# A change to a kernel

A Trainium2 kernel in raw Bass. Each change is traced through the code before it is run; then its result is given, and at the end why.

## The inputs

From the reference program:

~~~python
D_MODEL = 1024
BATCH = 1
SEQ = 512
DEPTH = 1
CHUNK = 64
GROUP_W = 512
N_GROUPS = 3
D_MIX = N_GROUPS * GROUP_W
H_A = 4
DH_A = GROUP_W // H_A
CONV_K = 4
POOL_WINDOWS = (2, 4, 8, 16)
N_POOL = len(POOL_WINDOWS)
DC_B = GROUP_W // N_POOL
H_C = 4
DH_C = GROUP_W // H_C
N_MEM = 256
EPS = 1e-6
_SIZES = (2 * GROUP_W, GROUP_W, GROUP_W, GROUP_W, 2 * H_A, GROUP_W, GROUP_W, GROUP_W, GROUP_W)
N_IN = sum(_SIZES)
_OFFS = tuple(int(v) for v in np.cumsum(_SIZES)[:-1])
SG_CHUNK = 128
SG_WIDTH = D_MODEL
SG_GROUPS = 8
SG_GROUP_DIM = SG_WIDTH // SG_GROUPS
GLA_HEADS = 4
GLA_KEY_DIM = D_MODEL // 2
GLA_VAL_DIM = D_MODEL
GLA_HEAD_K = GLA_KEY_DIM // GLA_HEADS
GLA_HEAD_V = GLA_VAL_DIM // GLA_HEADS
GLA_GATE_RANK = 16
GLA_GATE_TEMP = 16.0
GLA_CHUNK = 64
D_FF = 4 * D_MODEL
LN_EPS = 1e-5
DEEPNORM_ALPHA = (2.0 * DEPTH) ** 0.25
DEEPNORM_BETA = (8.0 * DEPTH) ** -0.25
D_IN = sum(SPLITS)
SPLIT_POINTS = [int(s) for s in np.cumsum(SPLITS)[:-1]]
def setup_inputs(seed=0):
    out = dict(first_inputs(seed))
    for name, value in second_inputs(seed + 1).items():
        if name != "x":
            out[name + "_2"] = value
    return out
def setup_inputs(seed=0):
    import zlib
    import numpy as np
    out = dict(_drawn_inputs(seed))
    spreads = {}
    factors = {'conv_b': 8.0,
     'mem_norm_g': 8.0,
     'b_in_2': 6.169,
     'sg_ln_g_2': 53.465,
     'sg_ln_b_2': 200.0,
     'sg_b_s_2': 6.223,
     'gla_w_gate2_2': 3.219,
     'gla_b_gate_2': 7.963,
     'gla_norm_g_2': 6.806,
     'ln1_b_2': 2.818,
     'ln2_b_2': 2.738,
     'pool_scale': 2.736,
     'mlstm_norm_g': 2.744}
    for name, (base, spread) in spreads.items():
        noise = np.random.default_rng([zlib.crc32(name.encode()), seed]).standard_normal(out[name].shape)
        drawn = base * np.exp(spread * noise) if base else spread * noise
        out[name] = __import__('jax').numpy.asarray(drawn.astype(out[name].dtype))
    for name, factor in factors.items():
        out[name] = (out[name] * factor).astype(out[name].dtype)
    return out
~~~

## The kernel

This version passes the check below. Parts that the changes do not touch are left out, as marked.

~~~python
import numpy as np
P = 128
S = 512
D = 1024
TT = S // P
KC = D // P
NMEM = 256
MT = NMEM // P
H = 4
GW = 512
RMS_EPS = 1e-6
LN_EPS = 1e-5
SCALE = float(P) ** -0.5
ALPHA = 2.0 ** 0.25
TEMP = 16
# ... lines 16 to 20 left out
K1 = 1024
# ... lines 22 to 37 left out
PAIRS = 8
P1, P5, P6, P2, P7, P3, P4 = range(7)
FF1_PRODUCTS = 7 * (PAIRS - 1)
# ... lines 41 to 77 left out
def two_blocks(nc, a, out, x1_spill, m_spill, s_spill):
# ... lines 79 to 96 left out
    def at(name, shape, offset, dt=f32):
        return nc.alloc_sbuf_tensor_at(name, shape, dt, offset=offset)
# ... lines 99 to 103 left out
    RAW = [place(f"w_raw{i}", [P, 2048]) for i in range(2)]
    WH = [place(f"w_hi{i}", [P, 2048], f32r) for i in range(2)]
    WL = [place(f"w_lo{i}", [P, 2048], f32r) for i in range(2)]
    XS = top[0]
    top[0] += 32 * K1
    TURNED = top[0]
    TH = place("act_t_hi", [P, KC, S], f32r)
    TL = place("act_t_lo", [P, KC, S], f32r)
    A = top[0]
# ... lines 113 to 124 left out
    SSQ = place("mean_squares", [P, 16])
    RST = place("rstd", [P, 16])
# ... lines 127 to 239 left out
    STATE = at("gla_state", [P, H, 256], A + 80 * K1)
    OJ = at("gla_o", [P, D], A + 84 * K1)
    L1G = at("ln1_g_all", [P, D], A + 72 * K1)
    F1 = at("ff_hidden", [P, 8, 2048], A + 16 * K1)
# ... lines 244 to 257 stand in the diff
    C1, C5, CU = [at(f"ff1_part{i}", [P, 512], XS + 2 * K1 * i) for i in range(3)]
    UPH = [at(f"w_ff1_hi{i}", [P, 4, 256], o, f32r) for i, o in
           enumerate((base + 16 * K1, base + 20 * K1, base + 24 * K1, base + 28 * K1, A + 80 * K1))]
    UPL = [at(f"w_ff1_lo{i}", [P, 4, 256], o, f32r) for i, o in
# ... lines 262 to 265 left out
    MH = [WH[0], at("w_hi3", [P, 2048], XS, f32r), WH[1]]
    ML_ = [WL[0], at("w_lo3", [P, 2048], XS + 8 * K1, f32r), WL[1]]
    MRAW = [at("w_raw2", [P, 2048], TURNED), RAW[0], RAW[1], at("w_raw3", [P, 2048], TURNED + 8 * K1)]
# ... lines 269 to 276 left out
    C_NORM, C_MEMN, C_CW, C_CB, C_MN, C_PS = 0, 8, 16, 48, 56, 60
# ... lines 278 to 282 left out
    with ctx:
# ... lines 284 to 287 left out
        w_hi, w_lo, w_used = sem("w_hi_done"), sem("w_lo_done"), sem("w_block_used")
# ... lines 289 to 291 left out
        own_lo = sem("w_lo_of_first_ff1_block")
# ... lines 293 to 296 left out
        w2_loaded, w2_hi, w2_lo = sem("w_ff1_block1_loaded"), sem("w_ff1_block1_hi"), sem("w_ff1_block1_lo")
        up_sum, up_hi, up_lo = sem("w_ff1_sums"), sem("w_ff1_hi"), sem("w_ff1_lo")
        h1_hi, h1_lo, left_sum, left_hi_done, left_lo_done = (sem(s) for s in ("h1_t_hi", "h1_t_lo", "h1_sums", "h1_sums_hi", "h1_sums_lo"))
        ff1_product, part_copied, parts_added, last_relu = (sem("ff1_" + s) for s in
# ... lines 301 to 304 left out
        bank_free = [sem(f"bank_free{b}") for b in range(8)]
# ... lines 306 to 341 left out
        turn, uses, block_done = {}, [0] * 8, {}
# ... lines 343 to 346 left out
        def free(ins, key):
            ins.then_inc(bank_free[turn[key][0]], 1)
        def drained(eng, key):
            b, u = turn[key]
            eng.wait_ge(bank_free[b], u + 1)
# ... lines 352 to 360 left out
        def tile_of(j):
            return slice(j * P, j * P + P)
        ff1_0 = first["ff1"]
        HI_0, LO_0 = len(blocks), len(blocks) - 1
# ... lines 365 to 458 left out
        wo2_done = {}
# ... lines 460 to 465 left out
        def wo2_left_of(i):
            if i in (P5, P6):
                return OSUM[:, :, :]
            return m_quadrant(*{P1: (0, 0), P2: (0, 1), P3: (0, 1), P7: (0, 0), P4: (1, 1)}[i])
        def vo_key(i, t):
            return ("vo", i // 7, VO_FIRST.get(i % 7, i % 7), t)
        up = a["w_ff1_2"][0].rearrange("(k c p) (q n f) -> q k n p c f", p=P, k=2, n=2, f=256)
        QUAD_IN = {P1: (0, 0), P2: (1, 0), P3: (1, 1)}
        SUM_OF = {P5: 1, P6: 2, P7: 3, P4: 4}
        def up_raw_tile(k, n):
            return RAW[n][:, 1024 * k:1024 * (k + 1)].rearrange("p (c f) -> p c f", c=4)
        def up_place(i):
            return up_raw_tile(*{P1: (0, 0), P5: (0, 1), P6: (0, 1), P2: (1, 0), P7: (0, 0), P3: (1, 1), P4: (1, 0)}[i])
# ... lines 479 to 488 stand in the diff
        def ff1_quadrant(q, m, n):
            return F1[:, q, :].rearrange("p (n t m c) -> p n t m c", n=2, t=2, m=2)[:, n, :, m, :]
        def two(t):
            return t.rearrange("p (t c) -> p t c", t=2)
# ... lines 493 to 500 left out
        def _(pe):
            n_used = [0]
            def take(b, key):
                turn[key] = (b, uses[b])
                if uses[b]:
                    pe.wait_ge(bank_free[b], uses[b])
# ... lines 507 to 514 left out
            def fm_block(n, xh, xl, between=None, chunk_ready=None):
                wh, wlo = weights(n, (WH, WL))
                pe.wait_ge(w_lo, n + 1)
# ... lines 518 to 563 left out
            def fm_block_by_halves(n, name, done, turns):
                wh, wlo = weights(n, (WH, WL))
                pe.wait_ge(w_lo, n + 1)
# ... lines 567 to 588 left out
            def tm_block(n, g, groups, lhs, tiles=TT, between=None):
                wh, wlo = weights(n, (WH, WL))
                by_halves = blocks[n][1] == "vm"
                if not by_halves:
                    pe.wait_ge(w_lo, n + 1)
                for j in range(tiles):
# ... lines 595 to 597 left out
                    for kk in range(4):
                        if by_halves and j == 0 and kk == 0: pe.wait_ge(w0_lo, n + 2)
                        if by_halves and j == 0 and kk == 2: pe.wait_ge(w_lo, n + 1)
# ... lines 601 to 853 left out
            def w_out_products():
                block_w = {n: (WH[slot_of(n)], WL[slot_of(n)]) for n in range(WO, WO + 4)}
                sum_w = {i: (WH[s], WL[s]) for i, s in WO_SLOT.items()}
                pe.wait_ge(w_lo, WO + 1)
                wo_product(0, block_w[WO], 2, begin=True, part=True)
                wo_done[M1] = (vo_first, 8)
                pe.wait_ge(w_lo, WO + 2)
                wo_done[M2] = wo_product(1, block_w[WO + 1], 2, onto=(vo_copied, 7))
                pe.wait_ge(w_lo, WO + 3)
# ... lines 863 to 872 left out
                pe.wait_ge(w_lo, WO + 4)
# ... lines 874 to 881 left out
            def wo2_product(i, between=None):
                wh, wl = (four_chunks(t) for t in wo2_right(i))
                lh, ll = wo2_left(i)
                pe.wait_ge(vo_lo, WO2_SPLITS + WO2_RIGHT.index(i) + 1)
                pe.wait_ge(x_lo, E_WO2 + WO2_LEFT.index(i) + 1)
# ... lines 887 to 931 left out
            for n in range(ff1_0):
# ... lines 933 to 952 left out
                elif n == GATES:
                    fm_block(n, TH, TL, lambda: thin(0, "thin_gates"), lambda k: drained(pe, ("xT", k)))
# ... lines 955 to 963 left out
            slot_before.update({WO + 2: block_done[WO - 1], Q: wo_done[M7], Q + 1: block_done[Q], GATES + 2: vo_done[M2], GATES + 3: vo_done[M3], GATES + 4: vo_done[M7], GATES + 5: vo_done[M4],
                                Q + 2: vo_done[V2_], Q + 3: vo_done[V3], Q + 4: vo_done[V7], Q + 5: vo_done[V4]})
            for i, before in {M1: block_done[GATES - 1], M2: block_done[GATES], M5: block_done[GATES + 1], M3: vo_done[M5],
                              M6: block_done[GATES + 2], M7: vo_done[M6], M4: block_done[GATES + 3],
                              V1: wo_done[M4], V2_: vo_done[V1], V5: block_done[Q + 1], V3: vo_done[V5],
                              V6: block_done[Q + 2], V7: vo_done[V6], V4: block_done[Q + 3]}.items():
                slot_before["vo", i] = before
            def ff1_pair_by_halves(turns):
                pair = weights(ff1_0, (WH, WL)), tuple(t[:, :].rearrange("p (k c) -> p k c", k=KC) for t in (W2H, W2L))
# ... lines 973 to 988 stand in the diff
                                    turn_row("h1T", h1_done, turns[b, t, k])
                            if half:
# ... lines 991 to 997 stand in the diff
                dst = ff1_bank(q, i)
# ... lines 999 to 1007 stand in the diff
                    pe.wait_ge(bank_free[b], uses[b])
                if q > 2:
                    if i == P1: pe.wait_ge(last_relu, q - 2)
                    if i == P5: pe.wait_ge(parts_added, 3 * (q - 2))
                if i == P6: pe.wait_ge(part_copied, 3 * (q - 1) + 1)
                if i == P7: pe.wait_ge(part_copied, 3 * (q - 1) + 3)
                if i == P3: pe.wait_ge(part_copied, 3 * (q - 1) + 2)
                if i == P4: pe.wait_ge(parts_added, 3 * (q - 1) + 2)
                new = i in (P1, P5, P2)
# ... lines 1017 to 1020 left out
                last.then_inc(ff1_product, 1)
# ... lines 1022 to 1041 left out
            def product_ready(p):
                pe.wait_ge(w_lo, LO_0 + p + 1)
# ... lines 1044 to 1060 left out
        def _(act):
# ... lines 1062 to 1066 left out
            def split(n, loads=0, more=0):
                w = blocks[n][2].shape[1] * blocks[n][2].shape[2]
                act.wait_ge(*((vm0_loaded, 16) if n == first["vm"] else (w_loaded[n % 2], loads + 16 * (n // 2 + 1 - (n % 2 == 0 and n > 2)))))
                if n >= 2 and slot_of(n) != 2:
                    s, v = slot_before.get(n, block_done.get(n - 2))
                    act.wait_ge(s, more + v)
                c0 = w // 2 if n in (1, 2, 3, GATES) else 0
                if c0 and n != 1:
                    act.activation(WH[n % 2][:, 0:c0], raw_of(n)[:, 0:c0], ACT.Copy).then_inc(w_half_hi, 1)
                act.activation(WH[slot_of(n)][:, c0:w], raw_of(n)[:, c0:w], ACT.Copy).then_inc(w_hi, 1)
# ... lines 1077 to 1101 left out
            def vo_first_copies():
                act.wait_ge(vo_first, 2)
                for t in range(2):
                    b = bank[VO_BANK[M1] + t]
                    act.activation(V[:, 2 + t, :, 0:P], quarters(b[:, :]), ACT.Copy).then_inc(vo_copied, 1)
                    act.activation(O[:, t, :], b[:, :], ACT.Copy, scale=-1.0).then_inc(vo_copied, 1)
                    act.activation(O[:, 2 + t, :], b[:, :], ACT.Copy, scale=-1.0).then_inc(vo_copied, 1)
# ... lines 1109 to 1134 left out
            def mean_squares(dst, src, c, before=0):
                if before:
                    act.wait_ge(squared, before)
                act.activation(dst, src, ACT.Square, scale=1 / 32, accum_out=SSQ[:, c:c + 1]).then_inc(squared, 1)
# ... lines 1139 to 1143 left out
            def mem_values_scaled():
                for j in range(MT):
                    drained(act, ("tm", first["vm"], j))
                    act.wait_ge(rstd_done, TT + j + 1)
                    act.activation(VM[:, j, :], VM[:, j, :], ACT.Copy, scale=RST[:, j:j + 1]).then_inc(vm_scaled, 1)
# ... lines 1149 to 1198 left out
            def squares_o(j):
                if j:
                    full(act, ("oT", j - 1, 1))
                for h in range(H):
                    b = full(act, ("o2", j, h // 2))
                    act.activation(OJ[:, h * DV:h * DV + DV], b[:, (h % 2) * DV:(h % 2 + 1) * DV], ACT.Square,
                                   scale=1 / 16, accum_out=SSQ[:, 10 + h:11 + h]).then_inc(squared, 1)
# ... lines 1206 to 1213 left out
            def side(n):
# ... lines 1215 to 1268 left out
                if n == GO - 3:
                    act.wait_ge(lv_qk, LAST_LEVEL + 6)
                    act.activation(ETOT[:, :], CUM[:, :].rearrange("p (c t) -> p c t", t=P)[:, :, P - 1], ACT.Exp,
                                   scale=1 / TEMP).then_inc(etot_done, 1)
                    act.activation(EE[:, :], CUM[:, :], ACT.Exp, scale=1 / TEMP).then_inc(qc_exp, 1)
                if n == GO - 2:
                    act.wait_ge(kd_arg, 1)
                    act.activation(EE[:, :], EE[:, :], ACT.Exp, scale=1 / TEMP).then_inc(kd_exp, 1)
# ... lines 1277 to 1288 left out
            def up_hi_of(g):
                q, i = 1 + g // 7, g % 7
                if i in QUAD_IN:
                    k, n = QUAD_IN[i]
                    act.wait_ge(up_raw[k][n], 16 * q)
                else:
                    act.wait_ge(up_sum, 4 * (q - 1) + SUM_OF[i])
                if g >= FF1_SLOTS:
                    act.wait_ge(ff1_product, g - FF1_SLOTS + 1)
                else:
                    act.wait_ge(*(block_done[ff1_0 + 1] if g == 4 else wo2_done[P4 if g < 2 else P7]))
                act.activation(UPH[g % FF1_SLOTS][:, :, :], up_place(i), ACT.Copy).then_inc(up_hi, 1)
            def drain(n):
# ... lines 1302 to 1311 left out
                if name in ("q", "k"):
                    c0 = 4 if name == "k" else 0
                    for key, c in fm:
                        b = full(act, key)
                        act.activation(QK[:, c0 + c, :], b[:, :], ACT.Identity, bias=col(C_CB + c0 + c),
                                       scale=col(C_CW + 24 + c0 + c)).then_inc(conv_first, 1)
# ... lines 1318 to 1358 left out
            def wo2_right_hi(i):
# ... lines 1360 to 1362 left out
                else:
                    act.wait_ge(quad_sum[WO2_QUEUE[r]], 16 * {P5: 1, P6: 2, P4: 3, P7: 1}[i])
# ... lines 1365 to 1370 left out
                if i == P2: act.wait_ge(*block_done[ff1_0 - 2])
                if i == P6: act.wait_ge(*block_done[ff1_0 - 1])
                if i == P7: act.wait_ge(*wo2_done[P1])
                if i == P4: act.wait_ge(*wo2_done[P2])
                act.activation(wo2_right(i)[0][:, :], ORAW[r][:, :], ACT.Copy).then_inc(vo_hi, 1)
            def wo2_left_hi_of(i):
                if i == P1: act.wait_ge(m_ready, 4)
                if i == P2:
                    act.wait_ge(m_ready, KC)
                    act.wait_ge(*block_done[ff1_0 - 1])
                if i in (P5, P6, P3, P7): act.wait_ge(vo_sum, WO2_SUMS + (P5, P6, P3, P7).index(i) + 1)
                if i == P3: act.wait_ge(*wo2_done[P1])
                if i == P4: act.wait_ge(vo_lo, WO2_SPLITS + WO2_RIGHT.index(P7) + 1)
                act.activation(wo2_left(i)[0][:, :, :], wo2_left_of(i), ACT.Copy).then_inc(x_hi, 1)
            def w_out2_operands():
# ... lines 1386 to 1409 stand in the diff
                act.activation(RES[:, j, :], RES[:, j, :], ACT.Identity, bias=NMR[:, j:j + 1],
                               scale=RST[:, j:j + 1]).then_inc(h1_done, 1)
            def h1_rows_hi(j):
                b = full(act, ("h1T", j, 0))
                for c in range(4):
                    ins = act.activation(H1T[:, c, tile_of(j)], b[:, tile_of(c)], ACT.Identity, bias=col(C_L1B + c), scale=col(C_L1G + c))
                free(ins, ("h1T", j, 0))
                for half in range(2):
                    drained(act, ("h1T", j, half))
                    c = slice(4 * half, 4 * half + 4)
                    act.activation(TH[:, c, tile_of(j)], H1T[:, c, tile_of(j)], ACT.Copy).then_inc(h1_hi, 1)
# ... lines 1421 to 1424 left out
            def wo_split(i, before):
# ... lines 1426 to 1428 left out
                act.activation(WH[WO_SLOT[i]][:, :], raw[:, :], ACT.Copy).then_inc(vo_hi, 1)
# ... lines 1430 to 1475 left out
            def mem_chunks_hi(c0, c1, s):
                act.wait_ge(memt_in[s], 16)
                for c in range(c0, c1):
                    act.activation(MEMH[:, c, :], MEMT[:, c, :], ACT.Copy, scale=col(C_MEMN + c)).then_inc(t_hi, 1)
            act.wait_ge(w0_loaded[0], 16)
            act.activation(WH[0][:, 0:512], RAW[0][:, 0:512], ACT.Copy).then_inc(w0_hi, 1)
# ... lines 1482 to 1484 left out
            act.activation(WH[0][:, 512:1024], RAW[0][:, 512:1024], ACT.Copy).then_inc(w_hi, 1)
            mem_chunks_hi(2, 4, 1)
            act.wait_ge(w1_loaded, 16)
            act.activation(WH[1][:, 0:1024], RAW[1][:, 0:1024], ACT.Copy).then_inc(w_half_hi, 1)
            act.wait_ge(w_loaded[0], 16)
            act.activation(WH[0][:, 1024:], RAW[0][:, 1024:], ACT.Copy).then_inc(w0_hi, 1)
# ... lines 1491 to 1514 left out
            def left_sum_hi(dst, src, need):
                act.wait_ge(left_sum, need)
                act.activation(dst, src, ACT.Copy).then_inc(left_hi_done, 1)
# ... lines 1518 to 1523 left out
            def right_hi(p):
                i, s = divmod(p, QUADS)
                if i in (M1, M3, M2):
                    act.wait_ge(quad_raw[s], 16 * (VO_LOADS[s] + 1 + (M1, M3, M2).index(i)))
                else:
                    act.wait_ge(quad_sum[s], 16 * (VO_ADDS[s] + 1 + (M5, M6, M4, M7).index(i)))
                if p == 0: act.wait_ge(ff1_product, FF1_PRODUCTS - 2)
                if p == 1: act.wait_ge(parts_added, 3 * (PAIRS - 1))
                if p == 2: act.wait_ge(ff1_product, FF1_PRODUCTS)
                if p >= 3: slot_left(p)
                act.activation(MH[split_slot(p)][:, :], MRAW[s][:, :], ACT.Copy).then_inc(w_hi, 1)
            def left_hi(p):
                i, s = divmod(p, QUADS)
                if i == M1: act.wait_ge(f1_done, 8 * s + 4)
                if i == M5: act.wait_ge(hidden_diff, s + 1)
                if i == M6: act.wait_ge(hidden_sums, s + 1)
                if i == M3: act.wait_ge(hidden_sums, QUADS + s + 1)
                if i == M7: act.wait_ge(hidden_sums, 2 * QUADS + s + 1)
                if p == 0: act.wait_ge(ff1_product, FF1_PRODUCTS - 5)
                if p == 1: act.wait_ge(ff1_product, FF1_PRODUCTS - 4)
                if p == 2: act.wait_ge(ff1_product, FF1_PRODUCTS)
                if p >= 3: slot_left(p)
                act.activation(MXH[split_slot(p)], left_of(i, s), ACT.Copy).then_inc(x_hi, 1)
            def part_copy(q, i):
                act.wait_ge(ff1_product, 7 * (q - 1) + i + 1)
                if q > 1 and i == P1: act.wait_ge(parts_added, 3 * (q - 1))
                act.activation({P1: C1, P5: C5, P6: CU}[i][:, :], ff1_bank(q, i)[:, :], ACT.Copy).then_inc(part_copied, 1)
            def relu_last(q):
                act.wait_ge(ff1_product, 7 * q)
                act.activation(ff1_quadrant(q, 1, 0), two(ff1_bank(q, P4)[:, :]), ACT.Relu).then_inc(last_relu, 1)
# ... lines 1554 to 1559 left out
                f = ff1_quadrant(q, *((0, 0), (1, 1), (0, 1))[r])
                act.activation(f, f, ACT.Square).then_inc(f1_done, 1)
            def square_last(q):
                act.wait_ge(last_relu, q)
# ... lines 1564 to 1579 stand in the diff
                if i == P4: relu_last(q)
                if g + FF1_SLOTS < FF1_PRODUCTS: up_hi_of(g + FF1_SLOTS)
                if i == P7: relu_sum(q, 0)
                if i == P3:
                    square_sum(q, 0)
                    relu_sum(q, 1)
                if i == P4:
                    square_sum(q, 1)
                if q > 1 and i == P1:
# ... lines 1589 to 1610 left out
        def _(dve):
# ... lines 1612 to 1616 left out
            def lower(dst, src, hi):
                return dve.tensor_tensor(dst, src, hi.bitcast(f32), ALU.subtract)
            def split(n, more=0):
                w = blocks[n][2].shape[1] * blocks[n][2].shape[2]
                c0 = w // 2 if n in (1, 2, 3, GATES) else 0
                if c0 and n != 1:
                    dve.wait_ge(w_half_hi, n)
                    ins = lower(WL[n % 2][:, 0:c0], raw_of(n)[:, 0:c0], WH[n % 2][:, 0:c0])
                    ins.then_inc(w0_lo, 1)
                dve.wait_ge(w_hi, more + (n + 1))
                lower(WL[slot_of(n)][:, c0:w], raw_of(n)[:, c0:w], WH[slot_of(n)][:, c0:w]).then_inc(w_lo, 1)
            def vo_split(i):
# ... lines 1629 to 1631 left out
                if c0:
                    dve.wait_ge(vo_hi, vo_count(i) - 1)
                    lower(lo[:, 0:c0], raw[:, 0:c0], hi[:, 0:c0]).then_inc(vo_lo, 1)
                dve.wait_ge(vo_hi, vo_count(i))
                lower(lo[:, c0:], raw[:, c0:], hi[:, c0:]).then_inc(vo_lo, 1)
# ... lines 1637 to 1657 left out
            def x_t_raw(u, m):
# ... lines 1659 to 1667 left out
                dve.tensor_tensor(XR[u][m][:, :, :], TH[:, :, c].bitcast(f32), TL[:, :, c].bitcast(f32), ALU.add).then_inc(xr_done, 1)
            def vo_left_lo_of(i):
                dve.wait_ge(vo_left_hi, vo_left_count(i))
                hi, lo = vo_left_slot(i)
                lower(lo[:, :, :], vo_sum_of(i), hi[:, :, :]).then_inc(vo_left_lo, 1)
            def vo_fold(i):
                u, m = divmod(i, 7)
                for t in range(2):
# ... lines 1676 to 1680 left out
                    if m in VO_FIRST:
# ... lines 1682 to 1685 left out
                        if t: dve.wait_ge(vo_added, 10 * u + 2 * list(VO_FIRST).index(m))
# ... lines 1687 to 2084 left out
            def x_chunks_lo(n):
                for c in TURN_X[n]:
                    dve.wait_ge(t_hi, KC + c + 1)
                    free(dve.scalar_tensor_tensor(TL[:, c, :], bank[4 + c % 4][:, :], col(C_NORM + c),
                                                  TH[:, c, :].bitcast(f32), ALU.mult, ALU.subtract), ("xT", c))
            def side(n):
# ... lines 2091 to 2094 left out
                if n in (2, first["u"]):
# ... lines 2096 to 2098 left out
                    lower(w, THIN_RAW[:, :, :].unsqueeze(2).to_broadcast(w.shape), THIN_W[i][:, :, :, 0:THIN]).then_inc(thin_lo, 1)
# ... lines 2100 to 2105 left out
                if n == LOW:
                    r = slice(4 * THIN, 6 * THIN)
                    dve.wait_ge(gate2_hi, 1)
                    lower(WG2S[r, :], WG2[r, :], WG2S[r, :]).then_inc(gate2_lo, 1)
# ... lines 2110 to 2187 left out
                if n == ff1_0 - 1: add_branches(4, 6)
            def rows_lo(name, j, t0):
                for i in range(2):
                    dve.wait_ge(t_hi, t0 + 2 * j + i + 1)
                    free(lower(TL[:, 4 * i:4 * i + 4, tile_of(j)], quarters(bank[2 + i][:, :]),
                               TH[:, 4 * i:4 * i + 4, tile_of(j)]), (name, j, i))
            def h1_right_chunks(j):
                b = full(dve, ("h1T", j, 1))
                for c in range(4):
# ... lines 2197 to 2208 stand in the diff
                if half == (1 if j < 2 else 0):
                    link(ins)
                    mean_var(j).then_inc(ln_var, 1)
            def h1_times_g(j):
                if j == 0: dve.wait_ge(ln_in, 16)
                full(dve, ("h1T", j, 1))
                dve.tensor_tensor(RES[:, j, :], RES[:, j, :], L1G[:, :], ALU.mult).then_inc(h1_done, 1)
            def up_sums(g):
                q, i = 1 + g // 7, g % 7
                b11, b12, b21, b22 = (up_raw_tile(k, n) for k in range(2) for n in range(2))
                if i == P5:
# ... lines 2220 to 2229 left out
                if i == P4:
                    dve.wait_ge(up_lo, 7 * (q - 1) + P2 + 1)
                    dve.tensor_tensor(b21, b21, b12, ALU.subtract).then_inc(up_sum, 1)
            def up_lo_of(g):
                dve.wait_ge(up_hi, g + 1)
                lower(UPL[g % FF1_SLOTS][:, :, :], up_place(g % 7), UPH[g % FF1_SLOTS][:, :, :]).then_inc(up_lo, 1)
# ... lines 2236 to 2277 left out
            def wo2_right_lo(i):
                dve.wait_ge(vo_hi, WO2_SPLITS + WO2_RIGHT.index(i) + 1)
                lower(wo2_right(i)[1][:, :], ORAW[WO2_RAW[i]][:, :], wo2_right(i)[0][:, :]).then_inc(vo_lo, 1)
            def wo2_left_lo_of(i):
                dve.wait_ge(x_hi, E_WO2 + WO2_LEFT.index(i) + 1)
                lower(wo2_left(i)[1][:, :, :], wo2_left_of(i), wo2_left(i)[0][:, :, :]).then_inc(x_lo, 1)
            def wo2_m_sum(i):
                if i == P5:
                    dve.wait_ge(m_ready, KC)
                    dve.wait_ge(*block_done[ff1_0 - 1])
                    ins = dve.tensor_tensor(OSUM[:, :, :], m_quadrant(1, 0), m_quadrant(1, 1), ALU.subtract)
                if i == P6: ins = dve.tensor_tensor(OSUM[:, :, :], OSUM[:, :, :], m_quadrant(0, 0), ALU.subtract)
                if i == P3:
                    dve.wait_ge(vo_sum, WO2_SUMS + 2)
                    ins = dve.tensor_tensor(m_quadrant(0, 1), m_quadrant(0, 1), OSUM[:, :, :], ALU.add)
                if i == P7: ins = dve.tensor_tensor(m_quadrant(0, 0), m_quadrant(0, 0), m_quadrant(1, 0), ALU.subtract)
                ins.then_inc(vo_sum, 1)
            def wo2_rows(m, n, t):
                return RES[:, 2 * m + t, 512 * n:512 * n + 512]
            def wo2_part_fold(i, t):
                r = wo2_rows(*{P1: (0, 0), P5: (1, 1), P6: (0, 1), P7: (1, 1)}[i], t)
                dve.wait_ge(vo_first, WO2_PARTS + WO2_PART[i] + t + 1)
                b = bank[(4 if i == P5 else 2) + t]
                if i == P7:
                    dve.wait_ge(vo_added, WO2_ADDS + WO2_PART[P5] + t + 1)
                    ins = dve.tensor_tensor(r, r, b[:, :], ALU.subtract)
                else:
                    ins = dve.scalar_tensor_tensor(r, r, ALPHA, b[:, :], ALU.mult, ALU.subtract if i == P6 else ALU.add)
                ins.then_inc(vo_added, 1)
            def wo2_last_fold(i, t):
                key = ("wo2", {P2: 6, P3: 4, P4: 2}[i], t)
                r = wo2_rows(*{P2: (0, 0), P3: (0, 1), P4: (1, 0)}[i], t)
                b = full(dve, key)
                if i != P4:
                    dve.wait_ge(vo_added, WO2_ADDS + WO2_PART[P1 if i == P2 else P6] + t + 1)
                    ins = dve.tensor_tensor(r, r, b[:, :], ALU.add)
                else:
                    ins = dve.scalar_tensor_tensor(r, r, ALPHA, b[:, :], ALU.mult, ALU.add)
                free(ins, key)
                drained(dve, key)
            def w_out2_operands():
# ... lines 2319 to 2363 stand in the diff
            def wo_split(i):
                dve.wait_ge(vo_hi, wo_count(i))
                lower(WL[WO_SLOT[i]][:, :], wo_raw_of(i)[0][:, :], WH[WO_SLOT[i]][:, :]).then_inc(vo_lo, 1)
            def x1_rows(m, n, t):
# ... lines 2368 to 2456 left out
            lower(WL[0][:, 0:512], RAW[0][:, 0:512], WH[0][:, 0:512]).then_inc(w0_lo, 1)
            mem_chunks_lo(0, 2)
            dve.wait_ge(w_hi, 1)
            lower(WL[0][:, 512:1024], RAW[0][:, 512:1024], WH[0][:, 512:1024]).then_inc(w_lo, 1)
            mem_chunks_lo(2, 4)
            dve.wait_ge(w_half_hi, 1)
            lower(WL[1][:, 0:1024], RAW[1][:, 0:1024], WH[1][:, 0:1024]).then_inc(w0_lo, 1)
            dve.wait_ge(w0_hi, 2)
            lower(WL[0][:, 1024:], RAW[0][:, 1024:], WH[0][:, 1024:]).then_inc(w0_lo, 1)
# ... lines 2466 to 2485 left out
            def squares(m):
                for t in range(2):
                    drained(dve, ("fm", ff1_0 + m, t))
# ... lines 2489 to 2491 left out
            def left_sums():
                a11, a12, a21, a22 = (turned(H1T, m, k) for m in range(2) for k in range(2))
                for half in range(2):
                    drained(dve, ("h1T", TT - 1, half))
                dve.wait_ge(h1_lo, 2 * TT)
# ... lines 2497 to 2503 left out
            def left_sum_lo(dst, src, hi, n):
                dve.wait_ge(left_hi_done, n)
                lower(dst, src, hi).then_inc(left_lo_done, 1)
            def add_part(q, i):
                m, n, part = {P2: (0, 0, C1), P7: (1, 1, C5), P3: (0, 1, CU)}[i]
                dve.wait_ge(ff1_product, 7 * (q - 1) + i + 1)
                dve.wait_ge(part_copied, 3 * (q - 1) + {P2: 1, P7: 2, P3: 3}[i])
# ... lines 2511 to 2515 left out
            def sum_two(s):
                dve.wait_ge(ff1_product, FF1_PRODUCTS - 1)
# ... lines 2518 to 2524 left out
            def right_lo(p):
                dve.wait_ge(w_hi, HI_0 + p + 1)
                lower(ML_[split_slot(p)][:, :], MRAW[p % QUADS][:, :], MH[split_slot(p)][:, :]).then_inc(w_lo, 1)
            def left_lo(p):
                dve.wait_ge(x_hi, E_FF2 + p + 1)
                lower(MXL[split_slot(p)], left_of(*divmod(p, QUADS)), MXH[split_slot(p)]).then_inc(x_lo, 1)
# ... lines 2531 to 2550 left out
            def last_norm(j, parts=1):
# ... lines 2552 to 2558 left out
                link(dve.reciprocal(RST[:, j:j + 1], RST[:, j:j + 1]))
                for i in range(parts):
                    h = slice(i * D // parts, (i + 1) * D // parts)
                    dve.scalar_tensor_tensor(RES[:, j, h], RES[:, j, h], RST[:, j:j + 1], L2B[:, h], ALU.mult,
                                             ALU.add).then_inc(h2_done, 1)
# ... lines 2564 to 2578 stand in the diff
                if i in (P2, P7, P3): add_part(q, i)
                if i == P7 and g + FF1_SLOTS < FF1_PRODUCTS: up_sums(g + FF1_SLOTS)
                if g + FF1_SLOTS < FF1_PRODUCTS: up_lo_of(g + FF1_SLOTS)
                if i not in (P2, P1) and g + FF1_SLOTS + 1 < FF1_PRODUCTS: up_sums(g + FF1_SLOTS + 1)
                if i == P4 and g + 7 < FF1_PRODUCTS: up_sums(g + 7)
                if i == P4 and q % 2 == 0:
                    difference(q // 2 - 1)
                if i == P1 and 2 <= q < 2 + TT: h1_times_g(q - 2)
# ... lines 2587 to 2626 left out
        def _(pool):
# ... lines 2628 to 2646 left out
            def add_weights(i, k, n):
                u, s = i // 7, int(i % 7 == M3)
                pool.wait_ge(vo_lo, vo_count(i))
                pool.dma_start(four_chunks(VOR[2 * u + s]), vo_w[u][k, n], accum_op=ALU.add).then_inc(quad_sum[s], 16)
# ... lines 2651 to 2664 left out
            def add_w_out(s, k, n):
                pool.dma_start(four_chunks(YOR[s]), wo_w[k][n], accum_op=ALU.add).then_inc(quad_sum[s], 16)
# ... lines 2667 to 2712 left out
            def add_w_out2(r, k, n, after):
                pool.wait_ge(vo_lo, WO2_SPLITS + WO2_RIGHT.index(after) + 1)
                pool.dma_start(four_chunks(ORAW[r]), wo2_w[k, n], accum_op=ALU.add).then_inc(quad_sum[WO2_QUEUE[r]], 16)
            add_w_out2(0, 0, 1, P1)
            add_w_out2(1, 0, 1, P3)
            add_w_out2(0, 1, 1, P5)
            pool.wait_ge(m_ready, KC)
# ... lines 2720 to 2726 stand in the diff
                pool.tensor_scalar(NMR[:, j:j + 1], MV[:, j, 0:1], RST[:, j:j + 1], -1.0, ALU.mult, ALU.mult).then_inc(centered, 1)
            for j in range(TT):
                pool.wait_ge(h1_done, TT + j + 1)
                pool.dma_start(RES[:, j, :], a["ln1_b_2"][0].partition_broadcast(P), accum_op=ALU.add).then_inc(ln_in, 16)
            def add_block(i, s, k, n):
                pool.wait_ge(w_lo, LO_0 + QUADS * i + s + 1)
                pool.dma_start(four_chunks(MRAW[s]), down[s, k, n], accum_op=ALU.add).then_inc(quad_sum[s], 16)
# ... lines 2734 to 2744 left out
        def _(sp):
            def load(n, src, more=0):
                if n >= 2:
                    sp.wait_ge(w_lo, more + (n - 1))
                k, c = blocks[n][2].shape[1:]
                sp.dma_start(RAW[n % 2][:, 0:k * c].rearrange("p (k c) -> p k c", c=c), src).then_inc(w_loaded[n % 2], 16)
            def load_part(n, k0, k1, s):
                c = slice(k0, k1)
                sp.dma_start(RAW[n][:, :].rearrange("p (k c) -> p k c", k=KC)[:, c, :], blocks[n][2][:, c, :]).then_inc(s, 16)
# ... lines 2754 to 2810 left out
            sp.dma_start(four_chunks(ORAW[0]), wo2_w[0, 0]).then_inc(quad_raw[WO2_QUEUE[0]], 16)
            sp.dma_start(four_chunks(ORAW[1]), wo2_w[1, 1]).then_inc(quad_raw[WO2_QUEUE[1]], 16)
            sp.wait_ge(w_lo, ff1_0 - 1)
            sp.dma_start(four_chunks(ORAW[2]), wo2_w[1, 0]).then_inc(quad_raw[WO2_QUEUE[2]], 16)
# ... lines 2815 to 2832 stand in the diff
                    sp.wait_ge(up_sum, 4 * (q - 1))
                    load_up(q, 0, 1)
                    sp.wait_ge(up_lo, 7 * (q - 2) + P3 + 1)
                    load_up(q, 1, 1)
                    sp.wait_ge(up_lo, 7 * (q - 2) + P4 + 1)
                    load_up(q, 1, 0)
            def load_quad(s, k, n):
                sp.dma_start(four_chunks(MRAW[s]), down[s, k, n]).then_inc(quad_raw[s], 16)
            for s in range(QUADS):
                if s == 0: sp.wait_ge(ff1_product, FF1_PRODUCTS - 5)
                if s == 1: sp.wait_ge(up_lo, FF1_PRODUCTS)
                if s == 3: sp.wait_ge(ff1_product, FF1_PRODUCTS)
                load_quad(s, 0, 0)
            for s in range(QUADS):
                sp.wait_ge(w_lo, LO_0 + QUADS * M4 + s + 1)
                load_quad(s, 1, 1)
            for s in range(QUADS):
                sp.wait_ge(w_lo, LO_0 + QUADS * M7 + s + 1)
# ... lines 2851 to 2864 left out
        half = P >> (l + 1)
# ... lines 2866 to 2898 left out
~~~

## The check

Each version is built for the chip and then run in the instruction-level simulator with its race detector on. The run must end, and the outputs must be finite and agree with the reference within bounds. A version can fail by a data race, a semaphore race, a deadlock, NaN or inf, wrong values, a read of memory that it has not written, or a refusal by the build. The simulator fills memory that was never written with NaN and refuses most reads of bytes that still belong to an earlier tile.

## Change 1, to the kernel above

~~~diff
--- before.py
+++ after.py
@@ -244,14 +244,13 @@
     ORAW = [at(f"w_out2_sums{i}", [P, 2048], A + (16 + 8 * i) * K1) for i in range(2)] + [RAW[0]]
     OH = [WH[2], at("w_out2_hi1", [P, 2048], A + 32 * K1, f32r), at("w_out2_hi2", [P, 2048], XS + 8 * K1, f32r), WH[0], WH[1]]
     OL = [WL[2], at("w_out2_lo1", [P, 2048], A + 80 * K1, f32r), at("w_out2_lo2", [P, 2048], XS + 16 * K1, f32r), WL[0], WL[1]]
-    WH.append(OH[2])
-    WL.append(OL[2])
+    WH.append(OH[1])
+    WL.append(OL[1])
     OLEFT = (XS, TURNED, TURNED + 8 * K1, TURNED + 16 * K1, XS + 24 * K1, A + 24 * K1)
     OLH, OLL = ([at(f"m_left{i}_{s}", [P, 4, 256], o + d, f32r) for i, o in enumerate(OLEFT)] for s, d in (("hi", 0), ("lo", 4 * K1)))
     OSUM = at("m_sum", [P, 4, 256], TURNED + 24 * K1)
-    W2 = at("w_ff1_block1", [P, 2048], A + 32 * K1)
-    W2H = at("w_ff1_block1_hi", [P, 2048], A + 80 * K1, f32r)
-    W2L = at("w_ff1_block1_lo", [P, 2048], A + 32 * K1, f32r)
+    W2H = at("w_ff1_block1_hi", [P, 2048], XS + 8 * K1, f32r)
+    W2L = at("w_ff1_block1_lo", [P, 2048], XS + 16 * K1, f32r)
     H1T = at("h1_t", [P, KC, S], A + 56 * K1)
     SAH = [at(f"h1_sum{i}_hi", [P, 4, 256], XS + 8 * K1 * (i - 1), f32r) for i in (2, 3, 4)]
     SAL = [at(f"h1_sum{i}_lo", [P, 4, 256], XS + 8 * K1 * (i - 1) + 4 * K1, f32r) for i in (2, 3, 4)]
@@ -479,10 +478,10 @@
         def turned(t, m, k):
             return t[:, 4 * k:4 * k + 4, 256 * m:256 * m + 256]
         def ff1_left(i):
-            if i in (P6, P7, P3):
-                j = {P6: 0, P7: 1, P3: 2}[i]
+            if i in (P6, P7, P5):
+                j = {P6: 0, P7: 1, P5: 2}[i]
                 return SAH[j], SAL[j]
-            m, k = {P1: (0, 0), P2: (0, 1), P5: (1, 0), P4: (1, 1)}[i]
+            m, k = {P1: (0, 0), P2: (0, 1), P3: (1, 0), P4: (1, 1)}[i]
             return turned(TH, m, k), turned(TL, m, k)
         def ff1_bank(q, i):
             return bank[(2 if q % 2 == 0 else 5) + {P2: 1, P5: 2, P3: 2}.get(i, 0)]
@@ -973,16 +972,15 @@
                 for half in range(2):
                     c = slice(half * S // 2, (half + 1) * S // 2)
                     for b, (wh, wlo) in enumerate(pair):
-                        if half == 0 and b == 0: pe.wait_ge(own_lo, 1)
-                        if half == 0 and b == 1: pe.wait_ge(w2_lo, 1)
+                        if half == 0 and b == 0: pe.wait_ge(own_lo, 16)
+                        if half == 0 and b == 1: pe.wait_ge(w2_lo, 16)
                         for t in range(2):
                             key = ("fm", ff1_0 + b, t)
                             if half == 0:
                                 take(2 * b + t, key)
                             for k in range(KC):
                                 if b == 0 and t == 0 and k % 4 == 0:
-                                    for j in (2 * half, 2 * half + 1):
-                                        pe.wait_ge(h1_lo, 2 * j + k // 4 + 1)
+                                    pe.wait_ge(h1_lo, (2, 4, 7, 8)[2 * half + k // 4])
                                 last = three(bank[2 * b + t][:, c], wh[:, k, tile_of(t)], wlo[:, k, tile_of(t)], TH[:, k, c], TL[:, k, c],
                                              k == 0, k == KC - 1)
                                 if half == 0 and (b, t, k) in turns:
@@ -991,7 +989,7 @@
                                 give(last, key)
                         b0, u = turn[key]
                         block_done[ff1_0 + b] = (bank_full[b0], u + 1)
-            ff1_pair_by_halves({(0, 1, 2): 2, (1, 0, 4): 3})
+            ff1_pair_by_halves({(1, 0, 0): 2, (1, 1, 0): 3})
             def ff1_multiply(q, i):
                 g = 7 * (q - 1) + i
                 lh, ll = ff1_left(i)
@@ -999,9 +997,8 @@
                 pe.wait_ge(up_lo, g + 1)
                 if q == 1:
                     if i == P1: pe.wait_ge(bank_free[5], uses[5])
-                    if i == P5:
-                        pe.wait_ge(bank_free[7], uses[7])
-                        pe.wait_ge(left_lo_done, 4)
+                    if i == P5: pe.wait_ge(bank_free[7], uses[7])
+                    if i in (P5, P6, P7, P3): pe.wait_ge(left_lo_done, (P5, P6, P7, P3).index(i) + 1)
                     if i == P2: pe.wait_ge(bank_free[6], uses[6])
                 if q == 2 and i in (P1, P5, P2):
                     b = {P1: 2, P5: 4, P2: 3}[i]
@@ -1386,24 +1383,29 @@
                 wo2_left_hi_of(P2)
                 wo2_left_hi_of(P5)
                 wo2_right_hi(P6)
+                wo2_left_hi_of(P6)
                 wo2_right_hi(P7)
-                wo2_left_hi_of(P6)
                 wo2_left_hi_of(P3)
+                wo2_left_hi_of(P7)
                 wo2_right_hi(P4)
-                wo2_left_hi_of(P7)
+                act.wait_ge(*wo2_done[P5])
+                split(ff1_0)
                 wo2_left_hi_of(P4)
+                act.wait_ge(w_hi, ff1_0 + 1)
+                act.activation(WL[4][:, :], WH[4][:, :].bitcast(f32), ACT.Copy, scale=-1.0).then_inc(w2_hi, 1)
+                act.wait_ge(w2_loaded, 16)
                 act.wait_ge(*wo2_done[P3])
-                split(ff1_0)
+                act.activation(W2H[:, :], RAW[1][:, :], ACT.Copy).then_inc(w2_hi, 1)
+                act.wait_ge(w2_hi, 2)
+                act.activation(W2L[:, :], W2H[:, :].bitcast(f32), ACT.Copy, scale=-1.0).then_inc(w2_hi, 1)
                 h1_normed(0)
                 h1_normed(1)
                 h1_rows_hi(0)
                 h1_rows_hi(1)
-                act.wait_ge(w2_loaded, 16)
-                act.activation(W2H[:, :], W2[:, :], ACT.Copy).then_inc(w2_hi, 1)
+                up_hi_of(0)
                 h1_normed(2)
+                h1_normed(3)
                 h1_rows_hi(2)
-                h1_normed(3)
-                up_hi_of(0)
                 h1_rows_hi(3)
             def h1_normed(j):
                 act.wait_ge(centered, j + 1)
@@ -1564,16 +1566,15 @@
                 f = ff1_quadrant(q, 1, 0)
                 act.activation(f, f, ACT.Square).then_inc(f1_done, 1)
             up_hi_of(1)
-            act.wait_ge(*block_done[ff1_0])
-            left_sum_hi(SAH[0][:, :, :], turned(H1T, 0, 0), 3)
+            left_sum_hi(SAH[2][:, :, :], turned(H1T, 1, 1), 1)
             up_hi_of(2)
-            left_sum_hi(SAH[1][:, :, :], turned(H1T, 1, 0), 3)
-            left_sum_hi(SAH[2][:, :, :], turned(H1T, 0, 1), 4)
             up_hi_of(3)
             relus(0)
             act.wait_ge(*block_done[ff1_0 + 1])
-            left_sum_hi(turned(TH, 1, 0), turned(H1T, 1, 1), 4)
+            left_sum_hi(SAH[0][:, :, :], turned(H1T, 0, 0), 3)
+            left_sum_hi(SAH[1][:, :, :], turned(H1T, 1, 0), 3)
             up_hi_of(4)
+            left_sum_hi(turned(TH, 1, 0), turned(H1T, 0, 1), 4)
             for g in range(FF1_PRODUCTS):
                 q, i = 1 + g // 7, g % 7
                 if i in (P1, P5, P6): part_copy(q, i)
@@ -2197,12 +2198,11 @@
                     ins = dve.tensor_scalar(H1T[:, 4 + c, tile_of(j)], b[:, tile_of(c)], col(C_L1G + 4 + c), col(C_L1B + 4 + c),
                                             ALU.mult, ALU.add)
                 free(ins, ("h1T", j, 1))
-            def h1_rows_lo(j):
-                for half in range(2):
-                    c = slice(4 * half, 4 * half + 4)
-                    drained(dve, ("h1T", j, half))
-                    dve.wait_ge(h1_hi, 2 * j + half + 1)
-                    lower(TL[:, c, tile_of(j)], H1T[:, c, tile_of(j)], TH[:, c, tile_of(j)]).then_inc(h1_lo, 1)
+            def h1_rows_lo(j, half):
+                c = slice(4 * half, 4 * half + 4)
+                drained(dve, ("h1T", j, half))
+                dve.wait_ge(h1_hi, 2 * j + half + 1)
+                lower(TL[:, c, tile_of(j)], H1T[:, c, tile_of(j)], TH[:, c, tile_of(j)]).then_inc(h1_lo, 1)
             def row_stats(j, half):
                 if j >= 2 and half == 1: dve.wait_ge(vo_added, WO2_ADDS + WO2_PART[P7] + j - 1)
                 ins = half_stats(RES, j, half)
@@ -2319,45 +2319,46 @@
                 wo2_m_sum(P5)
                 wo2_left_lo_of(P2)
                 wo2_left_lo_of(P5)
+                wo2_m_sum(P6)
                 wo2_right_lo(P6)
-                wo2_m_sum(P6)
                 wo2_left_lo_of(P6)
                 wo2_right_lo(P7)
                 dve.wait_ge(x1_back, 16)
                 for t in range(2): wo2_part_fold(P1, t)
                 wo2_m_sum(P3)
+                wo2_m_sum(P7)
                 wo2_part_fold(P5, 0)
                 wo2_left_lo_of(P3)
                 wo2_part_fold(P5, 1)
-                wo2_m_sum(P7)
+                wo2_left_lo_of(P7)
                 for t in range(2): wo2_last_fold(P2, t)
+                row_stats(0, 0)
+                wo2_part_fold(P6, 0)
                 wo2_right_lo(P4)
-                wo2_left_lo_of(P7)
-                for t in range(2): wo2_part_fold(P6, t)
-                for t in range(2): row_stats(t, 0)
+                wo2_part_fold(P6, 1)
+                wo2_last_fold(P3, 0)
+                row_stats(0, 1)
+                wo2_last_fold(P3, 1)
+                row_stats(1, 0)
+                row_stats(1, 1)
                 wo2_left_lo_of(P4)
+                for t in range(2): wo2_part_fold(P7, t)
+                h1_right_chunks(0)
+                row_stats(2, 1)
+                h1_rows_lo(0, 0)
+                row_stats(3, 1)
+                h1_right_chunks(1)
+                h1_rows_lo(1, 0)
+                h1_rows_lo(0, 1)
+                h1_rows_lo(1, 1)
                 for t in range(2):
-                    wo2_last_fold(P3, t)
-                    row_stats(t, 1)
-                for t in range(2): wo2_part_fold(P7, t)
-                dve.wait_ge(w_hi, ff1_0 + 1)
-                lower(WL[4][:, :], RAW[0][:, :], WH[4][:, :]).then_inc(own_lo, 1)
-                h1_right_chunks(0)
-                for t in range(2): row_stats(2 + t, 1)
-                wo2_last_fold(P4, 0)
-                row_stats(2, 0)
-                h1_right_chunks(1)
-                h1_rows_lo(0)
-                h1_rows_lo(1)
-                wo2_last_fold(P4, 1)
-                row_stats(3, 0)
-                dve.wait_ge(w2_hi, 1)
-                lower(W2L[:, :], W2[:, :], W2H[:, :]).then_inc(w2_lo, 1)
+                    wo2_last_fold(P4, t)
+                    row_stats(2 + t, 0)
                 h1_right_chunks(2)
-                h1_rows_lo(2)
+                up_lo_of(0)
+                for half in range(2): h1_rows_lo(2, half)
                 h1_right_chunks(3)
-                up_lo_of(0)
-                h1_rows_lo(3)
+                for half in range(2): h1_rows_lo(3, half)
             def wo_left_lo(x):
                 dve.wait_ge(x_hi, x + 1)
                 lower(wo_left(x)[1][:, :, :], wo_left_of(x), wo_left(x)[0][:, :, :]).then_inc(x_lo, 1)
@@ -2564,15 +2565,15 @@
             up_sums(1)
             left_sums()
             up_lo_of(1)
+            left_sum_lo(SAL[2][:, :, :], turned(H1T, 1, 1), SAH[2][:, :, :], 1)
             up_sums(2)
-            left_sum_lo(SAL[0][:, :, :], turned(H1T, 0, 0), SAH[0][:, :, :], 1)
             up_lo_of(2)
-            left_sum_lo(SAL[1][:, :, :], turned(H1T, 1, 0), SAH[1][:, :, :], 2)
-            left_sum_lo(SAL[2][:, :, :], turned(H1T, 0, 1), SAH[2][:, :, :], 3)
             up_lo_of(3)
             up_sums(4)
-            left_sum_lo(turned(TL, 1, 0), turned(H1T, 1, 1), turned(TH, 1, 0), 4)
+            left_sum_lo(SAL[0][:, :, :], turned(H1T, 0, 0), SAH[0][:, :, :], 2)
+            left_sum_lo(SAL[1][:, :, :], turned(H1T, 1, 0), SAH[1][:, :, :], 3)
             up_lo_of(4)
+            left_sum_lo(turned(TL, 1, 0), turned(H1T, 0, 1), turned(TH, 1, 0), 4)
             up_sums(6)
             for g in range(FF1_PRODUCTS):
                 q, i = 1 + g // 7, g % 7
@@ -2720,7 +2721,13 @@
             pool.dma_start(RES[:, :, :], x1_spill.rearrange("(j p) n -> p j n", p=P)).then_inc(x1_back, 16)
             load_all(L1G[:, :], a["ln1_g_2"][0], ln_in)
             add_w_out2(0, 1, 0, P6)
+            ff1_w = a["w_ff1_2"][0].rearrange("(k p) (b n) -> b p k n", p=P, n=256)
+            pool.wait_ge(w2_hi, 1)
+            pool.dma_start(WL[4][:, :].rearrange("p (k c) -> p k c", k=KC), ff1_w[0].bitcast(f32r), accum_op=ALU.add).then_inc(own_lo, 16)
             for j in range(TT):
+                if j == 1:
+                    pool.wait_ge(w2_hi, 3)
+                    pool.dma_start(W2L[:, :].rearrange("p (k c) -> p k c", k=KC), ff1_w[1].bitcast(f32r), accum_op=ALU.add).then_inc(w2_lo, 16)
                 pool.wait_ge(ln_var, TT + j + 1)
                 rstd(RST[:, j:j + 1], MV[:, j, 1:2], 1, 1.0, LN_EPS)
                 pool.wait_ge(rstd_done, roots[0])
@@ -2815,18 +2822,18 @@
             sp.wait_ge(vo_lo, WO2_SPLITS + WO2_RIGHT.index(P2) + 1)
             load(ff1_0, blocks[ff1_0][2])
             sp.wait_ge(*wo2_done[P5])
-            sp.dma_start(W2[:, :].rearrange("p (k c) -> p k c", k=KC),
+            sp.dma_start(RAW[1][:, :].rearrange("p (k c) -> p k c", k=KC),
                          a["w_ff1_2"][0].rearrange("(k p) n -> p k n", p=P)[:, :, 256:512]).then_inc(w2_loaded, 16)
             def load_up(q, k, n):
                 sp.dma_start(up_raw_tile(k, n), up[q, k, n]).then_inc(up_raw[k][n], 16)
             for q in range(1, PAIRS):
                 if q == 1:
-                    sp.wait_ge(w_lo, LO_0)
+                    sp.wait_ge(w_hi, ff1_0 + 1)
+                    load_up(q, 0, 0)
+                    load_up(q, 1, 0)
+                    sp.wait_ge(w2_hi, 2)
                     load_up(q, 0, 1)
                     load_up(q, 1, 1)
-                    sp.wait_ge(own_lo, 1)
-                    load_up(q, 0, 0)
-                    load_up(q, 1, 0)
                 else:
                     sp.wait_ge(up_lo, 7 * (q - 2) + P7 + 1)
                     load_up(q, 0, 0)
~~~

### Trace

1. The diff in order.
 - Block ff1_0's weights (`WH[4]`/`WL[4]`) move to A+32K / A+80K. `W2` disappears. `W2H`/`W2L` move to XS+8K / XS+16K.
 - `ff1_left`: P5 now takes SAH[2] and P3 takes turned(TH,1,0).
 - PE: `own_lo`/`w2_lo` thresholds become 16, the `h1_lo` thresholds become (2,4,7,8), the turns move, and `left_lo_done` is waited on per product.
 - ACT: reordered w_out2 section, an earlier split, two negated copies counted on `w2_hi`, and reordered left sums.
 - DVE: `h1_rows_lo` by half, a reordered w_out2 section, no `lower` for either pair block, and reordered left sums.
 - Pool: two accumulating DMAs that form the low parts.
 - SP: the second block is loaded into RAW[1], and `load_up` waits on `w_hi` and `w2_hi`.

2. Is A+32K free when ACT splits ff1_0? The old code loaded `W2` at that address after `wo2_done[P5]`. The new ACT stream waits `act.wait_ge(*wo2_done[P5])` before `split(ff1_0)`. WL[4] at A+80K is OL[1], the low half of the same pair, and its copy comes later on ACT. The old split into OH[2] followed `wo2_done[P3]`. The new W2H and W2L writes at OH[2]/OL[2] follow that same wait. OLEFT covers XS..XS+8K and XS+24K..XS+32K, so no left operand of this section sits in XS+8K..XS+24K. Closed.

3. Low part of the first block: `w_hi` reaches ff1_0+1, ACT writes -hi into WL[4] and `w2_hi` becomes 1. Pool waits 1, and the DMA adds w and increments `own_lo` by 16. PE waits 16. The result is w - hi, as before. For the second block `w2_loaded` is 16, the W2H copy gives `w2_hi` 2, ACT waits 2, and the W2L copy gives 3. Pool waits 3, adds ff1_w[1] (columns 256:512), and `w2_lo` becomes 16. All three `w2_hi` increments are from ACT in order.

4. Are these DMAs legal? Accumulation and any cast are on the Pool queue, which is where the Trainium skill's DMA page places both. Source and destination are both float32r of shape [128, 8, 256]. That page says a float32r source is read as float32 and a float32r destination casts. Could w be rounded before the addition, leaving zero? The page does not give the order of rounding and adding, so this stays a residual risk to values or the build. Each destination element is named once.

5. RAW reuse. RAW[1] is reloaded after `wo2_done[P5]`. P5's left sum itself waits `block_done[ff1_0 - 1]`, so the last user of RAW[1] has finished. `load_up(1,0,0)` and `(1,1,0)` write RAW[0] after `w_hi` ff1_0+1. No DVE reader of RAW[0] remains, since the `lower` is gone and the accumulation reads DRAM. The RAW[1] quadrants load after `w2_hi` 2, when the W2H copy has read it. Clean.

6. Counter orders in w_out2. ACT lefts before: P2, P5, P6, P3, P7, P4; after: the same. Rights before: P6, P7, P4; after: the same. The DVE low parts keep both orders, and `vo_sum` keeps P5, P6, P3, P7. `vo_added` keeps P1, P5, P6, P7 by t. `wo2_m_sum(P6)` moves ahead of `wo2_right_lo(P6)`, but `wo2_left_lo_of(P5)`, which waits for ACT's read of OSUM, still precedes it. `wo2_m_sum(P7)` changes m(0,0), whose readers were P1's left and P6's sum, both past. P7's left slot is independent of P4's right.

7. Can DVE block itself, now that P3 is folded before `wo2_left_lo_of(P4)`? In the old order P7's folds came after P3's folds, and P4's product takes banks 2 and 3, which P7 uses. So P4 already followed P3 on PE and no cycle arises. `wo2_right_lo(P4)` needs ACT's copy, which needs P2's product and a DMA gated on P6's low part, all earlier. `h1_right_chunks(1)` now precedes both P4 folds, where the old one came after the t=0 fold. The bank that row 1 is turned into is on a left-out line. The printed bank waits for q 1 name 5, 6 and 7, which points to rows in banks 4 to 7 but does not prove it.

8. Row statistics: (0,0) follows both P2 folds. (0,1) follows `wo2_last_fold(P3, 0)`, which ends in `drained`. (1,0),(1,1) follow t=1. (2,1),(3,1) wait on `vo_added` for P7, and (2,0),(3,0) follow P4's folds. `ln_var` counts in the order 0,1,2,3. Pool at j=1 waits `w2_hi` 3, and ACT reaches 3 before any `h1_normed`, so Pool and ACT form no cycle.

9. `h1_lo` runs (0,0)=1, (1,0)=2, (0,1)=3, (1,1)=4, (2,0)=5, (2,1)=6, (3,0)=7, (3,1)=8. First half: k 0..3 needs 2, k 4..7 needs 4. Second half: k 0..3 needs (3,0)=7, k 4..7 needs 8. The thresholds match exactly. `h1_hi` waits of 1, 3, 2, 4 match ACT's order. Turn 2 at (1,0,0) and turn 3 at (1,1,0) wait on `h1_done`. ACT runs `h1_normed(3)` before `h1_rows_hi(2)`, and `row_stats(3, 0)` is before `h1_right_chunks(2)` on DVE. `up_hi_of(0)` needs P4's product and RAW[0], both independent of the turns.

10. Left sums: is (1,1) final at `left_sum` 1? The body is left out. The sources and old needs fit S1=a21+a22 in (1,1), S3 in (1,0), S2 in (0,0) at 3, S4 in (0,1) at 4. S1 needs the original a21 and S2 needs S1, so S1 comes first under that form. P5 then reads S1 from SAH[2], and P3 reads S4 from turned(TH,1,0), the quadrant that no direct product uses. `left_lo_done` 1, 2, 3, 4 goes P5, P6, P7, P3 on DVE and PE alike, and `left_hi_done` goes in the same order on ACT.

11. Overlap with the pair weights: SAH[0] and SAH[1] cover XS+8K..XS+24K and are written after `block_done[ff1_0 + 1]`. SAH[2] at XS+24K is written after `up_hi_of(0)` has waited for `wo2_done[P4]`. TH(1,0) is written after the pair too. UPH[4] at A+80K waits `block_done[ff1_0 + 1]`. F1[:,2] at A+32K belongs to q=2, later still. `up_hi_of(2)` and `up_hi_of(3)` lose ACT's removed `block_done[ff1_0]` wait, but write the base slots, gated by `wo2_done[P7]`. The exact `base` line is left out.

12. Weighing: thresholds, counter orders and overlays agree wherever lines are printed. The riskiest new access is the accumulating DMA into WL[4]/W2L, ordered by `w2_hi` before it and by the 16-count waits after it. What is left over is its float32r rounding and the hidden bank of row 1. The forecast is a pass.

Verdict before the run: it passes the check (chance of passing: 80 in 100).

### Result

The version failed with a data race.

~~~text
RaceCondition: Single-core race (core 0)
READ(act_t_hi_55) without proper synchronization with prior op WRITE(w_raw2_253) that updates w_quadrants0_loaded to 80, but this READ only waited on w_quadrants0_loaded >= 64. The prior op is SDMA packets on HWDGE queue of SP (qSPDynamicHW) engines 0,1,2,3,4,5,6,7,8,9,10,11,12,13,14,15 (#111 on engine 0).
Prior Instruction I-10390 :  SP DMACopy wait:S[ff1_product_done]>=44 out=[dt.float32@w_raw2_253_set:[[2048, 128], [512, 4], [1, 512]]] in=[dt.float32@in_w_ff2_2_set:[[1024, 128], [131072, 4], [1, 512]]] queue=qSPDynamicHW mode=Copy oob_is_err=True cce_op=AluOpType.bypass single_packet=False ant_dge_precooked=True  update:S[w_quadrants0_loaded]+=16
Current Instruction I-5736 :  PE Matmult wait:S[ff1_part_copied]>=20 out=[dt.float32@bank7_set:[[512, 128], [1, 256]]] in=[dt.float32r@act_t_hi_55_set+256:[[4096, 128], [1, 256]], dt.float32r@w_ff1_hi2_240_set:[[1024, 128], [1, 128]]] start_tensor_calc=False stop_tensor_calc=False tile_size=(128, 128) tile_position=(0, 0) 
~~~

## Trying a fix

The SP load of `MRAW[0]` (w_raw2, at TURNED) waits `ff1_product` 44, and a PE matmul still reads TH there. Its `part_copied` wait of 20 is 3*(7-1)+2, pair 7's P3. Counts 43 to 49 are P1, P5, P6, P2, P7, P3, P4, so 44 covers only P5. The changed `ff1_left` gives P3 `turned(TH, 1, 0)`, inside the 8K of `MRAW[0]`; P5 read it before. The 80 and 64 are w_quadrants0_loaded counts. The load must wait for P3, count 48, `FF1_PRODUCTS - 1`. Moving P3's operand back would undo this swap with P5. `left_hi(0)` has the same 44; its slot's place is left out, but is likely the matching half of TL, so it gets 48 too. Later left slots follow it on ACT.

~~~diff
--- before.py
+++ after.py
@@ -1542,5 +1542,5 @@
                 if i == M3: act.wait_ge(hidden_sums, QUADS + s + 1)
                 if i == M7: act.wait_ge(hidden_sums, 2 * QUADS + s + 1)
-                if p == 0: act.wait_ge(ff1_product, FF1_PRODUCTS - 5)
+                if p == 0: act.wait_ge(ff1_product, FF1_PRODUCTS - 1)
                 if p == 1: act.wait_ge(ff1_product, FF1_PRODUCTS - 4)
                 if p == 2: act.wait_ge(ff1_product, FF1_PRODUCTS)
@@ -2847,5 +2847,5 @@
                 sp.dma_start(four_chunks(MRAW[s]), down[s, k, n]).then_inc(quad_raw[s], 16)
             for s in range(QUADS):
-                if s == 0: sp.wait_ge(ff1_product, FF1_PRODUCTS - 5)
+                if s == 0: sp.wait_ge(ff1_product, FF1_PRODUCTS - 1)
                 if s == 1: sp.wait_ge(up_lo, FF1_PRODUCTS)
                 if s == 3: sp.wait_ge(ff1_product, FF1_PRODUCTS)
~~~

Count 48 puts both overwrites after P3, the last reader of the first TH and TL halves. P3 needs no later load, only pair 7's three part copies and earlier low parts. The new risk is a deadlock if the left-out call of `left_hi(0)` stands before `part_copy` of P6, since P7 waits for that copy; it more likely follows it. A hidden fault in the reordered sections or the float32r accumulation also remains possible. Chance of passing: 82 in 100.

The patched version passed the check.

The run confirms that waiting for 48 removes the race and does not deadlock; it was not run on a chip. The patch cures the fault but delays the loads of `MRAW[0]` to `MRAW[2]` until P3 ends. "44 covers only P5" is false: it covers P1 too. P3 needs "only" copies and low parts is also false: P5 waits `parts_added` 15. The `left_hi` hunk and its call order rest on left-out lines, untested alone.

## Why change 1 failed

An overwriting load must be ordered after every earlier read of its bytes, here by waiting for the product count of the last reader. The rule comes from the code and the message. Before the change P5 was that reader in the last pair, so the printed wait protected the quadrant. A chip could be harmed, since nothing keeps the load of `w_ff2_2` from landing before or during P3's reads.

The trace in hindsight. Step 10 followed the move: "P3 reads S4 from turned(TH,1,0), the quadrant that no direct product uses." It checked the value held and the `left_lo_done` counts, and assumed that the quadrant stays alive as long as P3 needs it in every pair.

For this quadrant, step 11 tested only when the new sum is written ("TH(1,0) is written after the pair too"). It never asked who overwrites `TH` at the end of the seven pairs. No step visited `MRAW` or `load_quad`, though both are printed. Step 12's claim that the overlays agree wherever lines are printed is therefore false.

The float32r doubt of steps 4 and 12 was not the failure. The patched version keeps those accumulating DMAs and passed in the simulator.

To carry over. When a change swaps which product reads a reused operand buffer, find the last read before each later overwrite of those bytes, and check that the overwrite is ordered after it, also where the waits stand outside the diff. Checking that the new value is written before its first read covers only half of its life.
